# Rework of the opening stage: input and weight load order, first RMS norm, layer-0 modulation in four groups of two blocks, PE filler matmuls, early FFN products, and the constants array split in two

A Trainium2 kernel in Tile, reviewed for correctness before it was run.

## The reference

~~~python
import math
import jax
import jax.numpy as jnp
from jax import lax
import numpy as np
D_MODEL = 1024
BATCH = 1
SEQ = 256
DEPTH = 2
CTX_LEN = 256
GRID_W = 64
HEAD_DIM = 64
ROPE_BASE = 10000.0
Q_BLOCK = 128
EPS = 1e-6
N_MOD = 9
N_BRANCH = 4
BRANCH_W = D_MODEL // 2
A_Q_HEADS = BRANCH_W // HEAD_DIM
A_KV_HEADS = 2
A_GROUP = A_Q_HEADS // A_KV_HEADS
B_CH = BRANCH_W
CONV_W = 31
C_HEADS = BRANCH_W // (2 * HEAD_DIM)
C_V_DIM = 2 * HEAD_DIM
D_GROUPS = 4
D_GROUP_CH = BRANCH_W // D_GROUPS
D_FF = 256 * ((8 * D_MODEL // 3 + 255) // 256)
ATTN_SCALE = HEAD_DIM ** -0.5
IN_SIZES = (A_Q_HEADS * HEAD_DIM, A_KV_HEADS * HEAD_DIM, A_KV_HEADS * HEAD_DIM,
            2 * B_CH,
            C_HEADS * 2 * HEAD_DIM, C_HEADS * 2 * HEAD_DIM, C_HEADS * C_V_DIM,
            D_GROUPS * D_GROUP_CH,
            N_BRANCH * D_MODEL)
IN_COLS = sum(IN_SIZES)
kernel_name = 'hybrid_prefix_dit_block'
def rms_norm(x, g):
    xf = x.astype(jnp.float32)
    y = xf * lax.rsqrt(jnp.mean(xf * xf, axis=-1, keepdims=True) + EPS)
    return (y * g.astype(jnp.float32)).astype(x.dtype)
def layer_norm(x, g, b):
    xf = x.astype(jnp.float32)
    mu = jnp.mean(xf, axis=-1, keepdims=True)
    xc = xf - mu
    var = jnp.mean(xc * xc, axis=-1, keepdims=True)
    return (xc * lax.rsqrt(var + EPS) * g.astype(jnp.float32) + b.astype(jnp.float32)).astype(x.dtype)
def modulate(x, shift, scale):
    return x * (1 + scale) + shift
def adaln(cond, w, b):
    m = jax.nn.silu(cond) @ w + b
    return m.reshape(cond.shape[0], N_MOD, 1, D_MODEL)
def swiglu(x, w1, w3, w2):
    return (jax.nn.silu(x @ w1) * (x @ w3)) @ w2
def half_ffn(h, shift, scale, gate, g, w1, w3, w2):
    n = modulate(rms_norm(h, g), shift, scale)
    return h + 0.5 * gate * swiglu(n, w1, w3, w2)
def split_cols(z):
    offs, acc = [], 0
    for s in IN_SIZES[:-1]:
        acc += s
        offs.append(acc)
    return jnp.split(z, offs, axis=-1)
def axial_rope_tables(n_tokens):
    rows = n_tokens // GRID_W
    row = jnp.broadcast_to(jnp.arange(rows)[:, None], (rows, GRID_W)).reshape(-1).astype(jnp.float32)
    col = jnp.broadcast_to(jnp.arange(GRID_W)[None, :], (rows, GRID_W)).reshape(-1).astype(jnp.float32)
    half = HEAD_DIM // 2
    inv = ROPE_BASE ** (-jnp.arange(0, half, 2, dtype=jnp.float32) / half)
    ang_r = row[:, None] * inv
    ang_c = col[:, None] * inv
    ang = jnp.concatenate([ang_r, ang_r, ang_c, ang_c], axis=-1)
    return jnp.cos(ang), jnp.sin(ang)
def apply_rope(x, cos, sin):
    shape = (x.shape[1],) + (1,) * (x.ndim - 3) + (HEAD_DIM,)
    cos, sin = cos.reshape(shape), sin.reshape(shape)
    x1, x2, x3, x4 = jnp.split(x, 4, axis=-1)
    rot = jnp.concatenate([-x2, x1, -x4, x3], axis=-1)
    return (x * cos + rot * sin).astype(x.dtype)
def blockwise(fn, q, k, v):
    b, s = q.shape[:2]
    nb = s // Q_BLOCK
    qb = jnp.moveaxis(q.reshape((b, nb, Q_BLOCK) + q.shape[2:]), 1, 0)
    out = lax.map(lambda qi: fn(qi, k, v), qb)
    out = jnp.moveaxis(out, 0, 1)
    return out.reshape((b, s) + out.shape[3:])
def gqa_heads(aq, ak, av, qk_g):
    b, t = aq.shape[:2]
    q = rms_norm(aq.reshape(b, t, A_KV_HEADS, A_GROUP, HEAD_DIM), qk_g[0])
    k = rms_norm(ak.reshape(b, t, A_KV_HEADS, HEAD_DIM), qk_g[1])
    v = av.reshape(b, t, A_KV_HEADS, HEAD_DIM)
    return q, k, v
def gqa_attend(q, k, v):
    s = jnp.einsum('bqkgd,btkd->bkgqt', q, k).astype(jnp.float32) * ATTN_SCALE
    p = jax.nn.softmax(s, axis=-1).astype(v.dtype)
    return jnp.einsum('bkgqt,btkd->bqkgd', p, v)
def diff_heads(cq, ck, cv):
    b, t = cq.shape[:2]
    q = cq.reshape(b, t, C_HEADS, 2, HEAD_DIM)
    k = ck.reshape(b, t, C_HEADS, 2, HEAD_DIM)
    v = cv.reshape(b, t, C_HEADS, C_V_DIM)
    return q, k, v
def diff_attend(q, k, v, lam):
    s = jnp.einsum('bqhpd,bthpd->bhpqt', q, k).astype(jnp.float32) * ATTN_SCALE
    p = jax.nn.softmax(s, axis=-1)
    w = (p[:, :, 0] - lam * p[:, :, 1]).astype(v.dtype)
    return jnp.einsum('bhqt,bthe->bqhe', w, v)
def diff_out(o, g, lam_init):
    o = rms_norm(o, g) * (1.0 - lam_init)
    return o.reshape(o.shape[:2] + (BRANCH_W,))
def conv_module(u, conv_w, conv_b, ln_g, ln_b):
    a, g = jnp.split(u, 2, axis=-1)
    y = a * jax.nn.sigmoid(g)
    y = lax.conv_general_dilated(y, conv_w[:, None, :], window_strides=(1,),
                                 padding=[(CONV_W // 2, CONV_W // 2)],
                                 dimension_numbers=('NWC', 'WIO', 'NWC'),
                                 feature_group_count=B_CH) + conv_b
    return jax.nn.silu(layer_norm(y, ln_g, ln_b))
def fourier_mix(u):
    b, t = u.shape[:2]
    z = u.astype(jnp.float32).reshape(b, t, D_GROUPS, D_GROUP_CH)
    f = jnp.fft.fft2(z, axes=(1, 3), norm='ortho').real
    return f.reshape(b, t, BRANCH_W).astype(u.dtype)
def merge(y_a, y_b, y_c, y_d, gate_logits, w_branch, w_out):
    y = jnp.stack([y_a, y_b, y_c, y_d], axis=2)
    proj = jnp.einsum('btnc,ncd->btnd', y, w_branch)
    g = jax.nn.sigmoid(gate_logits.reshape(gate_logits.shape[:2] + (N_BRANCH, D_MODEL)))
    return jnp.einsum('btnd,btnd->btd', g, proj) @ w_out
def token_mixing(n, nc, w_in, qk_norm_a, conv_w, conv_b, conv_ln_g, conv_ln_b,
                 diff_lam, diff_subln_g, w_branch, w_out, lam_init, cos, sin, update_ctx):
    aq, ak, av, bu, cq, ck, cv, du, gl = split_cols(n @ w_in)
    aqc, akc, avc, buc, cqc, ckc, cvc, duc, glc = split_cols(nc @ w_in)
    lp = diff_lam.astype(jnp.float32)
    lam = jnp.exp(jnp.sum(lp[0] * lp[1])) - jnp.exp(jnp.sum(lp[2] * lp[3])) + lam_init
    qa, ka, va = gqa_heads(aq, ak, av, qk_norm_a)
    qa, ka = apply_rope(qa, cos, sin), apply_rope(ka, cos, sin)
    qac, kac, vac = gqa_heads(aqc, akc, avc, qk_norm_a)
    y_a = blockwise(gqa_attend, qa, jnp.concatenate([ka, kac], axis=1), jnp.concatenate([va, vac], axis=1))
    y_a = y_a.reshape(y_a.shape[:2] + (BRANCH_W,))
    qd, kd, vd = diff_heads(cq, ck, cv)
    qd, kd = apply_rope(qd, cos, sin), apply_rope(kd, cos, sin)
    qdc, kdc, vdc = diff_heads(cqc, ckc, cvc)
    y_c = blockwise(lambda qi, k, v: diff_attend(qi, k, v, lam), qd,
                    jnp.concatenate([kd, kdc], axis=1), jnp.concatenate([vd, vdc], axis=1))
    y_c = diff_out(y_c, diff_subln_g, lam_init)
    y_b = conv_module(bu, conv_w, conv_b, conv_ln_g, conv_ln_b)
    y_d = fourier_mix(du)
    y = merge(y_a, y_b, y_c, y_d, gl, w_branch, w_out)
    if not update_ctx:
        return y, None
    y_a_ctx = gqa_attend(qac, kac, vac)
    y_a_ctx = y_a_ctx.reshape(y_a_ctx.shape[:2] + (BRANCH_W,))
    y_c_ctx = diff_out(diff_attend(qdc, kdc, vdc, lam), diff_subln_g, lam_init)
    y_b_ctx = conv_module(buc, conv_w, conv_b, conv_ln_g, conv_ln_b)
    y_d_ctx = fourier_mix(duc)
    y_ctx = merge(y_a_ctx, y_b_ctx, y_c_ctx, y_d_ctx, glc, w_branch, w_out)
    return y, y_ctx
def setup_inputs(seed: int = 0) -> dict:
    key = jax.random.key(seed)
    ks = jax.random.split(key, 21)
    def nrm(k, shape, scale):
        return jax.random.normal(k, shape, jnp.float32) * scale
    return {
        'x': nrm(ks[0], (BATCH, SEQ, D_MODEL), 1.0),
        'c': nrm(ks[1], (BATCH, D_MODEL), 1.0),
        'ctx': nrm(ks[2], (BATCH, CTX_LEN, D_MODEL), 1.0),
        'c_ctx': nrm(ks[3], (D_MODEL,), 1.0),
        'ada_w': nrm(ks[4], (DEPTH, D_MODEL, N_MOD * D_MODEL), 0.5 * D_MODEL ** -0.5),
        'ada_b': nrm(ks[5], (DEPTH, N_MOD * D_MODEL), 0.01),
        'norm_g': 1.0 + nrm(ks[6], (DEPTH, 3, D_MODEL), 0.02),
        'ffn_w1': nrm(ks[7], (DEPTH, 2, D_MODEL, D_FF), D_MODEL ** -0.5),
        'ffn_w3': nrm(ks[8], (DEPTH, 2, D_MODEL, D_FF), D_MODEL ** -0.5),
        'ffn_w2': nrm(ks[9], (DEPTH, 2, D_FF, D_MODEL), D_FF ** -0.5),
        'w_in': nrm(ks[10], (DEPTH, D_MODEL, IN_COLS), D_MODEL ** -0.5),
        'qk_norm_a': 1.0 + nrm(ks[11], (DEPTH, 2, HEAD_DIM), 0.02),
        'conv_w': nrm(ks[12], (DEPTH, CONV_W, B_CH), CONV_W ** -0.5),
        'conv_b': nrm(ks[13], (DEPTH, B_CH), 0.01),
        'conv_ln_g': 1.0 + nrm(ks[14], (DEPTH, B_CH), 0.02),
        'conv_ln_b': nrm(ks[15], (DEPTH, B_CH), 0.01),
        'diff_lam': nrm(ks[16], (DEPTH, 4, HEAD_DIM), 0.1),
        'diff_subln_g': 1.0 + nrm(ks[17], (DEPTH, C_V_DIM), 0.02),
        'w_branch': nrm(ks[18], (DEPTH, N_BRANCH, BRANCH_W, D_MODEL), BRANCH_W ** -0.5),
        'w_out': nrm(ks[19], (DEPTH, D_MODEL, D_MODEL), D_MODEL ** -0.5),
        'final_g': 1.0 + nrm(ks[20], (D_MODEL,), 0.02),
    }
def reference(x, c, ctx, c_ctx, ada_w, ada_b, norm_g, ffn_w1, ffn_w3, ffn_w2, w_in, qk_norm_a,
              conv_w, conv_b, conv_ln_g, conv_ln_b, diff_lam, diff_subln_g, w_branch, w_out, final_g):
    cos, sin = axial_rope_tables(x.shape[1])
    h, hc = x, ctx
    for l in range(DEPTH):
        update_ctx = l < DEPTH - 1
        lam_init = 0.8 - 0.6 * math.exp(-0.3 * l)
        m = adaln(c, ada_w[l], ada_b[l])
        mc = adaln(c_ctx[None, :], ada_w[l], ada_b[l])
        h = half_ffn(h, m[:, 0], m[:, 1], m[:, 2], norm_g[l, 0], ffn_w1[l, 0], ffn_w3[l, 0], ffn_w2[l, 0])
        hc = half_ffn(hc, mc[:, 0], mc[:, 1], mc[:, 2], norm_g[l, 0], ffn_w1[l, 0], ffn_w3[l, 0], ffn_w2[l, 0])
        n = modulate(rms_norm(h, norm_g[l, 1]), m[:, 3], m[:, 4])
        nc = modulate(rms_norm(hc, norm_g[l, 1]), mc[:, 3], mc[:, 4])
        y, y_ctx = token_mixing(n, nc, w_in[l], qk_norm_a[l], conv_w[l], conv_b[l], conv_ln_g[l],
                                conv_ln_b[l], diff_lam[l], diff_subln_g[l], w_branch[l], w_out[l],
                                lam_init, cos, sin, update_ctx)
        h = h + m[:, 5] * y
        h = half_ffn(h, m[:, 6], m[:, 7], m[:, 8], norm_g[l, 2], ffn_w1[l, 1], ffn_w3[l, 1], ffn_w2[l, 1])
        if update_ctx:
            hc = hc + mc[:, 5] * y_ctx
            hc = half_ffn(hc, mc[:, 6], mc[:, 7], mc[:, 8], norm_g[l, 2], ffn_w1[l, 1], ffn_w3[l, 1], ffn_w2[l, 1])
    return rms_norm(h, final_g)
_drawn_inputs = setup_inputs
def setup_inputs(seed=0):
    import zlib
    import numpy as np
    out = dict(_drawn_inputs(seed))
    spreads = {}
    factors = {'ada_b': 3.831,
     'norm_g': 6.366,
     'qk_norm_a': 8.0,
     'conv_b': 30.493,
     'conv_ln_g': 31.728,
     'conv_ln_b': 60.013,
     'diff_lam': 3.535,
     'diff_subln_g': 27.154,
     'final_g': 8.793}
    for name, (base, spread) in spreads.items():
        noise = np.random.default_rng([zlib.crc32(name.encode()), seed]).standard_normal(out[name].shape)
        drawn = base * np.exp(spread * noise) if base else spread * noise
        out[name] = jnp.asarray(drawn.astype(out[name].dtype))
    for name, factor in factors.items():
        out[name] = (out[name] * factor).astype(out[name].dtype)
    return out
~~~

## The kernel before

This version passed the check below.

Parts that the change does not touch are left out, as marked.

~~~python
import math
from contextlib import ExitStack, nullcontext
import numpy as np
import concourse.bacc as bacc
import concourse.bass as bass
import concourse.tile as tile
from concourse import mybir
from concourse.bass_utils import run_bass_kernel_spmd
F32 = mybir.dt.float32
F32R = mybir.dt.float32r
AF = mybir.ActivationFunctionType
ALU = mybir.AluOpType
AX = mybir.AxisListType
E = mybir.EngineType
PSUM = bass.MemoryType.PSUM
L, D, FF = 2, 1024, 2816
DB, FB = D // 128, FF // 128
T = 256
EPS = 1e-6
A_Q, A_K, A_V, B_A, B_G, C_Q, C_K, C_V, D_U, GATE = (
    0, 512, 640, 768, 1280, 1792, 2304, 2816, 3328, 3840)
TAPS = 31
PAD = 15
LAT, CTX, ALL = slice(0, T), slice(T, 2 * T), slice(0, 2 * T)
N_CHUNKS = L * ((2 * 3 * DB * FB + DB * 62 + 16 * DB + 64) // 8 + 72)
def a_cols(j):
    return np.concatenate([np.arange(64 * j, 64 * j + 64), np.arange(256 + 64 * j, 256 + 64 * j + 64)])
SMALL = {}
# ... lines 29 to 36 left out
N_SMALL = _at + 24
CONSTS = {}
# ... lines 39 to 43 left out
N_CONST = _at
EARLY = CONSTS["cos"][0]
def constants():
# ... lines 47 to 55 left out
    ang = np.tile(np.concatenate([row, row, col, col], axis=1).T, (2, 1))
# ... lines 57 to 85 left out
class Chunk:
    def __init__(self, hi, lo):
        self.hi, self.lo = hi, lo
    def __getitem__(self, k):
# ... lines 90 to 92 left out
class Build:
    def __init__(self, nc, tc, es, d):
# ... lines 95 to 97 left out
        pool = lambda name, **kw: es.enter_context(tc.tile_pool(name=name, **kw))
# ... lines 99 to 105 left out
        for i in range(2):
            self.tiny.tile([128, 8], F32, tag="rs", name=f"rs{i}", bufs=2)
        self.tiny.tile([128, 1], F32, tag="warm", name="warm", bufs=1)
        self.lam = [f.tile([128, 4], F32, name=f"lam{l}") for l in range(L)]
        self.eps = f.tile([128, 1], F32, name="eps")
        self.small = f.tile([128, N_SMALL], F32, name="small")
        self.mod = [f.tile([128, 72, 2], F32, name=f"mod{l}") for l in range(L)]
        self.zero = f.tile([128, 32], F32, name="zero")[:, 0:1]
        self.const = f.tile([128, EARLY], F32, name="const")
        self.st = f.tile([128, DB, 32], F32, name="st")
        self.h = f.tile([128, DB, 2 * T], F32, name="h")
        self.nh = f.tile([128, DB, 2 * T], F32R, name="nh")
        self.nl = f.tile([128, DB, 2 * T], F32R, name="nl")
    def sm(self, *key):
        o, w = SMALL[key if len(key) > 1 else key[0]]
        return self.small[:, o:o + w]
    def cst(self, name):
        o, w = CONSTS[name]
        return self.const[:, o:o + w] if o < EARLY else self.late[:, o - EARLY:o - EARLY + w]
    def temp(self, name, n=512):
        return self.tmp.tile([128, n], F32, tag="t", name=name, bufs=4)
    def held(self, name, n=512):
        return self.tmp.tile([128, n], F32, tag="held", name=name, bufs=2)
    def acc(self, name):
        return self.ps.tile([128, 512], F32, tag="acc", name=name, bufs=2)
    def pair(self, name):
        return self.ps.tile([128, 512], F32, tag="pair", name=name, bufs=2)
    def aux(self, name):
        return self.ps.tile([128, 512], F32, tag="aux", name=name, bufs=4)
    def raw(self, desc, pool=None, tag="raw", bufs=3, soon=True):
        i = len(self.order)
        self.order.append(desc)
        r = (pool or self.wp).tile([128, 1024], F32, tag=tag, name=f"{tag}{i}", bufs=bufs)
        with self.tc.high_priority() if soon else nullcontext():
            self.nc.sync.dma_start(out=r, in_=self.d["wst"][i])
        return r
    def cut(self, r, low="vector", pool=None, bufs=3, into=None):
        i = len(self.order)
        with self.tc.high_priority():
            if into is None:
                hi, lo = ((pool or self.wp).tile([128, 8, 128], F32R, tag=n, name=f"{n}{i}", bufs=bufs) for n in ("hi", "lo"))
            else:
                hi, lo = (into[:, c].rearrange("p (a b) -> p a b", a=8) for c in (0, 1))
            hv, lv = (t.rearrange("p a b -> p (a b)") for t in (hi, lo))
            self.nc.scalar.activation(out=hv, in_=r, func=AF.Copy)
            getattr(self.nc, low).tensor_tensor(out=lv, in0=r, in1=hv.bitcast(F32), op=ALU.subtract)
        return Chunk(hi, lo)
    def chunk(self, desc):
        return self.cut(self.raw(desc))
    def columns(self, name, idx, cols):
        return [(name, idx, np.arange(128 * k, 128 * k + 128), cols) for k in range(8)]
    def column(self, name, idx, cols):
        return self.chunk(self.columns(name, idx, cols))
    def mm3(self, out, w, x, start, stop):
        mm = self.nc.tensor.matmul
        mm(out, w[0], x[0], start=start, stop=False)
        mm(out, w[0], x[1], start=False, stop=False)
        mm(out, w[1], x[0], start=False, stop=stop)
    def mm_pair(self, out, w, k, start, stop):
        mm = self.nc.tensor.matmul
        mm(out, w[0], self.nh[:, k], start=start, stop=False)
        mm(out[:, CTX], w[1], self.nh[:, k, LAT], start=False, stop=stop)
    def split(self, hi, lo, src, scale=1.0):
        nc = self.nc
        nc.scalar.activation(out=hi, in_=src, func=AF.Copy, scale=scale)
        if scale == 1.0:
            nc.vector.tensor_tensor(out=lo, in0=src, in1=hi.bitcast(F32), op=ALU.subtract)
        else:
            nc.vector.scalar_tensor_tensor(out=lo, in0=src, scalar=scale, in1=hi.bitcast(F32), op0=ALU.mult,
                                           op1=ALU.subtract)
    def n(self, k, cols):
        return self.nh[:, k, cols], self.nl[:, k, cols]
    def start(self, pool):
        nc, d = self.nc, self.d
        nc.sync.dma_start(out=self.small, in_=d["small"])
        for cols in (LAT, CTX):
            nc.sync.dma_start(out=self.h[:, :, cols], in_=d["h0"][:, :, cols])
        nc.sync.dma_start(out=self.const, in_=d["const"][:, 0:EARLY])
        raw, columns, banks = [], [], {}
        first = [(f"p{n}_{i}", f"ffn_w{n}", i) for i in (0, 1) for n in (1, 3)]
        groups = [range(a, b) for a, b in ((0, 1), (1, 2), (2, 4), (4, 6), (6, 8))]
        loaded = (1, 2, 3, 4, 4)
        for gi, group in enumerate(groups):
            i, n = len(self.order), len(group)
            rows = [(np.arange(128 * k, 128 * k + 128),
                     np.concatenate([m * D + 128 * b + 32 * g + np.arange(32) for g in range(4) for b in group
                                     for m in (0, 1)])) for k in range(DB)]
            pieces = [("ada_w", (0,), r, c[128 * p:128 * p + 128]) for r, c in rows for p in range(2 * n)]
            self.order += [pieces[8 * c:8 * c + 8] for c in range(2 * n)]
            raw.append(pool.tile([128, DB, 256 * n], F32, name=f"adaraw{gi}"))
            with self.tc.high_priority():
                nc.sync.dma_start(out=raw[gi].rearrange("p k f -> p (k f)").rearrange("p (c f) -> p c f", f=1024),
                                  in_=d["wst"][i:i + 2 * n].rearrange("c p f -> p c f"))
            for key, name, i in first[len(columns):loaded[gi]]:
                columns.append(self.raw(self.columns(name, (0, 0), np.arange(128 * i, 128 * i + 128))))
        nc.vector.memset(self.eps, EPS)
        nc.vector.memset(self.zero, 0.0)
        nc.vector.memset(self.st, 0.0)
        nc.scalar.activation(out=self.st[:, :, 0:2], in_=self.sm("cond").rearrange("p (k s) -> p k s", s=2),
                             func=AF.Silu)
        ssum = self.held("ssum")
        for cols in (LAT, CTX):
            q = pool.tile([128, DB, T], F32, tag="q", name=f"q{cols.start}", bufs=1)
            nc.scalar.activation(out=q, in_=self.h[:, :, cols], func=AF.Square)
            nc.vector.tensor_reduce(out=ssum[:, cols], in_=q.rearrange("p b t -> p t b"), axis=AX.X, op=ALU.add)
        turn = self.rstd(ssum, 512, D, "n00")
        done, ready, split = [0] * len(first), 0, 0
        for gi, group in enumerate(groups + [()]):
            n = len(group)
            if n:
                ps = self.aux(f"ada0{gi}")
                for k in range(DB):
                    for g in range(4):
                        nc.tensor.matmul(ps[32 * g:32 * g + 32, 0:64 * n], self.st[:, k, :],
                                         raw[gi][:, k, 64 * n * g:64 * n * (g + 1)], start=k == 0, stop=k == DB - 1)
                if gi == 0:
                    r = turn()
                    parts = [self.norm_parts(0, 0, s, r[:, c]) for s, c in enumerate((LAT, CTX))]
                t = self.temp(f"adat0{gi}", 64 * n)
                nc.vector.transpose(out=t, in_=ps[:, 0:64 * n])
                for m in (0, 1):
                    self.modulated(0, m, t.rearrange("p (b m r) -> p m b r", m=2, r=32)[:, m, :, 0:2],
                                   slice(group[0], group[-1] + 1))
                for b in group:
                    for part in zip(*parts):
                        for f in part:
                            f(b)
            for i in range(split):
                if i not in banks:
                    banks[i] = (self.acc, self.pair)[i % 2](first[i][0])
                for k in range(done[i], ready):
                    self.mm3(banks[i], columns[i][k], self.n(k, ALL), k == 0, k == DB - 1)
                done[i] = ready
            ready += n
            for i in range(split, loaded[gi] if n else 0):
                columns[i] = self.cut(columns[i], pool=pool, bufs=4)
            split = loaded[gi] if n else split
        self.early = {first[i][0]: banks[i] for i in banks}
        c = pool.tile([128, 2, D], F32, tag="q", name="condrow", bufs=1)
        nc.sync.dma_start(out=c, in_=d["cond"])
        nc.scalar.activation(out=c, in_=c, func=AF.Silu)
        self.cond = self.dram.tile([128, 2, D], F32, name="cond", tag="cond", bufs=1)
        nc.sync.dma_start(out=self.cond, in_=c)
    def ada(self, l, m, pool):
        nc = self.nc
        raw, st = [], {}
        def load(k):
            raw.append(self.raw([("ada_w", (l,), np.arange(128 * k, 128 * k + 128),
                                  (m * D + 32 * g + (np.arange(DB) * 128)[:, None] + np.arange(32)[None, :]).ravel())
                                 for g in range(4)], pool, "adaraw", DB - 1, False))
        def step(k):
            if k == 0:
                st["ps"] = self.aux(f"ada{l}{m}")
            for g in range(4):
                nc.tensor.matmul(st["ps"][32 * g:32 * g + 32, 0:256], self.st[:, k, :], raw[k][:, 256 * g:256 * g + 256],
                                 start=k == 0, stop=k == DB - 1)
            if k == 0:
                load(DB - 1)
        def end():
            t = self.temp(f"adat{l}{m}", 256)
            nc.vector.transpose(out=t, in_=st["ps"][:, 0:256])
            self.modulated(l, m, t.rearrange("p (b r) -> p b r", r=32)[:, :, 0:2])
        for k in range(DB - 1):
            load(k)
        return [lambda k=k: step(k) for k in range(DB)], end
    def ada_rows(self, l, ms, cond, products):
        nc = self.nc
        nc.sync.dma_start(out=cond, in_=self.cond)
        def step(m, b):
            r = self.raw([("ada_w.T", (l,), m * D + 128 * b + np.arange(128), np.arange(D))])
            for s in range(2):
                nc.vector.scalar_tensor_tensor(out=products[:, s], in0=r, scalar=1.0, in1=cond[:, s], op0=ALU.mult,
                                               op1=ALU.mult, accum_out=self.mod[l][:, m * DB + b, s:s + 1])
            if b == DB - 1:
                self.modulated(l, m, self.mod[l][:, m * DB:(m + 1) * DB, :])
        return [lambda m=m, b=b: step(m, b) for m in ms for b in range(DB)]
    def modulated(self, l, m, x, blocks=slice(0, DB)):
        nc = self.nc
        n = blocks.stop - blocks.start
        v = self.mod[l][:, m * DB + blocks.start:m * DB + blocks.stop, :]
        wide = lambda a: a[:, blocks].unsqueeze(2).broadcast_to([128, n, 2])
        nc.vector.tensor_tensor(out=v, in0=x, in1=wide(self.sm("ada_b", l)[:, m * DB:(m + 1) * DB]), op=ALU.add)
        if m in (1, 4, 7):
            nc.vector.scalar_tensor_tensor(out=v, in0=v, scalar=1.0,
                                           in1=wide(self.sm("norm_g", l)[:, (m // 3) * DB:(m // 3 + 1) * DB]),
                                           op0=ALU.add, op1=ALU.mult)
        elif m in (2, 8):
            nc.vector.tensor_scalar(out=v, in0=v, scalar1=0.5, scalar2=None, op0=ALU.mult)
    def square(self, b, cols):
        nc = self.nc
        n = cols.stop - cols.start
        if b == 0:
            if cols.start == 0:
                self.ssum = self.held("ssum")
            nc.scalar.activation(out=self.ssum[:, cols], in_=self.h[:, b, cols], func=AF.Square)
            return lambda: None
        s = self.aux(f"sq{b}")
        nc.scalar.activation(out=s[:, 0:n], in_=self.h[:, b, cols], func=AF.Square)
        return lambda: nc.vector.tensor_tensor(out=self.ssum[:, cols], in0=self.ssum[:, cols], in1=s[:, 0:n], op=ALU.add)
    def rstd(self, x, n, count, name, heads=1):
        nc = self.nc
        ps = self.aux(f"{name}_ps")
        nt = n // 128
        m = nt * heads
        for i in range(nt):
            nc.tensor.transpose(ps[:, 128 * i:128 * i + 128], x[:, 128 * i:128 * i + 128], self.cst("ident"))
        r = self.tiny.tile([128, 8], F32, tag="rs", name=f"{name}_s", bufs=2)
        nc.vector.tensor_reduce(out=r[:, 0:m], in_=ps[:, 0:n].rearrange("p (m f) -> p m f", m=m), axis=AX.X, op=ALU.add)
        nc.scalar.activation(out=r[:, 0:m], in_=r[:, 0:m], func=AF.Sqrt, scale=1.0 / count, bias=self.eps)
        nc.vector.reciprocal(out=r[:, 0:m], in_=r[:, 0:m])
        w = self.tmp.tile([128, 512], F32, tag="rstd", name=f"{name}_w", bufs=1)
        nc.vector.tensor_copy(out=w[:, 0:n].rearrange("p (m f) -> p m f", m=m),
                              in_=r[:, 0:m].unsqueeze(2).broadcast_to([128, m, n // m]))
        def turn(ps=ps):
            for i in range(nt):
                nc.tensor.transpose(ps[:, 128 * i:128 * i + 128], w[:, 128 * i:128 * i + 128], self.cst("ident"))
            return ps[:, 0:n]
        return turn
    def norm_parts(self, l, which, s, r, pooled=()):
        nc = self.nc
        cols = (LAT, CTX)[s]
# ... lines 327 to 331 left out
        def start(b):
# ... lines 333 to 337 left out
            else:
                nc.vector.scalar_tensor_tensor(out=t[b], in0=self.h[:, b, cols], scalar=scale, in1=r, op0=ALU.mult,
                                               op1=ALU.mult)
        def high(b):
            if b in pooled:
                nc.scalar.activation(out=self.nh[:, b, cols], in_=t[b], func=AF.Copy)
            else:
                nc.scalar.activation(out=self.nh[:, b, cols], in_=t[b], func=AF.Identity, bias=mods(b)[1])
        def low(b):
            hi, lo = self.nh[:, b, cols], self.nh[:, b, CTX] if (l, which) == (L - 1, 2) else self.nl[:, b, cols]
            if b in pooled:
# ... lines 349 to 368 left out
    def park(self, cols):
        self.parked = self.dram.tile([DB, 128, 512], F32, name="parked", tag="parked", bufs=1)
        for b in range(DB):
            self.nc.sync.dma_start(out=self.parked[b, :, cols], in_=self.h[:, b, cols])
    def project(self, l, m, b, block, n, x, w, h0=None, warm=False):
        p = self.acc(f"pr{l}{m}{b}")
        for k in range(n):
            self.mm3(p[:, 0:w], block(b, k), [t[:, 0:w] for t in x(k)], k == 0, k == n - 1)
            if k == n - 1:
                self.epilogue(l, m, b, p, slice(0, w), h0)()
                if warm:
                    t = self.tiny.tile([128, 1], F32, tag="warm", name="warm", bufs=1)
                    self.nc.scalar.activation(out=t, in_=self.ssum[:, 0:1], func=AF.Sqrt)
            if k % 8 == 7 or k == n - 1:
                yield
    def epilogue(self, l, m, b, p, cols, h0=None):
        h = self.h[:, b]
        for s, c in enumerate((LAT, CTX)):
# ... lines 387 to 389 left out
        return self.square(b, cols)
    def close(self, l, m, last, block, n, x, w, h0s, closing, fill=(), fill_end=None, early=0):
        l2, which, first = closing
        two = lambda i: (self.acc, self.pair) if i < 2 else (self.aux, self.aux)
# ... lines 394 to 448 left out
    def context(self, l, which):
# ... lines 450 to 453 left out
        return [lambda: turn.append(self.norm_rstd(l, which, 1)), norm]
    def halves(self, banks, widths, paired=False):
        alone = not self.after
        if paired:
# ... lines 458 to 472 left out
    def ffn(self, l, j, streams, rounds, closing):
# ... lines 474 to 476 left out
        with self.tc.tile_pool(name=f"ffn{l}{j}", bufs=1) as pool:
            gh = pool.tile([128, FB, w], F32R, name="gh")
            gl = pool.tile([128, FB, w], F32R, name="gl")
            spare = lambda i, name, dt: pool.tile([128, 2, D], dt, tag=f"spare{i}", name=name, bufs=1)
# ... lines 481 to 486 left out
            chunks = {}
            def column(name, i, key, bank):
                if key in early:
                    return early[key]
# ... lines 491 to 524 left out
    def ffn_last(self, l, j):
        nc = self.nc
        with self.tc.tile_pool(name=f"ffn{l}{j}", bufs=1) as pool:
            gh, gl = (pool.tile([128, FB, T], F32R, name=n) for n in ("gh", "gl"))
            row = lambda name: pool.tile([128, D], F32, name=name)
# ... lines 530 to 532 left out
            self.halves(list(early.values()), None, True)
            def column(name, i, key, bank):
                if key in early:
                    return early[key]
# ... lines 537 to 576 left out
            def chunk(k):
                raw = self.raw([("ffn_w2", (l, j), np.arange(128 * k, 128 * k + 128), np.arange(128 * b, 128 * b + 128))
                                for b in range(DB)])
                kept = pool.tile([128, 2, D], F32R, name=f"w2_{k}") if FB - late <= k < FB - 3 else None
# ... lines 581 to 588 left out
            sums = self.tiny.tile([128, 8], F32, tag="rs", name="sums", bufs=2)
            root = self.tiny.tile([128, 8], F32, tag="rs", name="root", bufs=2)
            def residual(t, c, i):
# ... lines 592 to 594 left out
                nc.vector.tensor_tensor(out=v, in0=p, in1=gate[:, c], op=ALU.mult)
                nc.vector.tensor_tensor(out=y, in0=v, in1=y, op=ALU.add)
                nc.scalar.activation(out=v, in_=y, func=AF.Square, accum_out=sums[:, 4 * t + i:4 * t + i + 1])
            def factor(t, n):
                r = root[:, t:t + 1]
                nc.vector.tensor_reduce(out=r, in_=sums[:, 4 * t:4 * t + n], axis=AX.X, op=ALU.add)
                nc.scalar.activation(out=r, in_=r, func=AF.Sqrt, scale=1.0 / D, bias=self.eps)
                nc.vector.reciprocal(out=r, in_=r)
                return r
            def store(t, c):
                nc.sync.dma_start(out=self.d["out"][t, :, c], in_=ht[t][:, c])
            cut = lambda f, n=512: slice(512 * f, 512 * f + n)
            for k in range(FB - late):
                chunk(k)
                for t in range(2):
                    for f in range(2):
                        down(k, t, f)
            for k in range(FB - late, FB):
                chunk(k)
                for f in range(2):
                    down(k, 0, f)
            for f in range(2):
                residual(0, cut(f), f)
            for k in range(FB - late, FB):
                down(k, 1, 0)
            r = factor(0, 2)
            for f in range(2):
                y = ht[0][:, cut(f)]
                nc.vector.scalar_tensor_tensor(out=y, in0=y, scalar=r, in1=gain[:, cut(f)], op0=ALU.mult, op1=ALU.mult)
                store(0, cut(f))
            residual(1, cut(0), 0)
            early_gain = ht[1][:, cut(0)]
            nc.vector.tensor_tensor(out=early_gain, in0=early_gain, in1=gain[:, cut(0)], op=ALU.mult)
            for k in range(FB - late, FB):
                down(k, 1, 1)
            quarters = (slice(512, 768), slice(768, 1024))
            for i, c in enumerate(quarters):
                residual(1, c, 1 + i)
            r = factor(1, 3)
            nc.scalar.activation(out=early_gain, in_=early_gain, func=AF.Copy, scale=r)
            store(1, cut(0))
            y = ht[1][:, cut(1)]
            nc.vector.scalar_tensor_tensor(out=y, in0=y, scalar=r, in1=gain[:, cut(1)], op0=ALU.mult, op1=ALU.mult)
            store(1, cut(1))
    def lambdas(self):
        nc = self.nc
        raw, prod = self.temp("lamraw", 512), self.temp("lamprod", 256)
        nc.sync.dma_start(out=raw, in_=self.d["lam"])
        v = raw.rearrange("p (a b d) -> p a b d", b=2, d=64)
        pv = prod.rearrange("p (a d) -> p a d", d=64)
        nc.vector.tensor_tensor(out=pv, in0=v[:, :, 0], in1=v[:, :, 1], op=ALU.mult)
        for l, lam in enumerate(self.lam):
            init = lambda_init(l)
            nc.vector.tensor_reduce(out=lam[:, 0:2], in_=pv[:, 2 * l:2 * l + 2], axis=AX.X, op=ALU.add)
            nc.scalar.activation(out=lam[:, 0:2], in_=lam[:, 0:2], func=AF.Exp)
            nc.vector.tensor_tensor(out=lam[:, 2:3], in0=lam[:, 1:2], in1=lam[:, 0:1], op=ALU.subtract)
            nc.vector.tensor_scalar(out=lam[:, 2:3], in0=lam[:, 2:3], scalar1=-init, scalar2=None, op0=ALU.add)
            nc.vector.tensor_scalar(out=lam[:, 3:4], in0=self.sm("sub_g", l), scalar1=1.0 - init, scalar2=None,
                                    op0=ALU.mult)
    def mixing_first(self, l):
        return [self.columns("w_in", (l,), np.arange(c, c + 128)) for c in (A_K, A_V, B_G)]
    def mixing(self, l, closing):
        nc = self.nc
        S = 2 if l == 0 else 1
        streams = (0, 1)[:S]
        w = T * S
        cols = slice(0, w)
        with self.tc.tile_pool(name=f"mix{l}", bufs=2) as mp:
            tl = lambda tag, name, bufs, shape=(128, 512), dt=F32: mp.tile(list(shape), dt, tag=tag, name=name,
                                                                            bufs=bufs)
            early = {"ak": self.pair("ak"), "av": self.pair("av"), "bg0": self.acc("bg0")}
            self.late = mp.tile([128, N_CONST - EARLY], F32, name="late", bufs=1)
            self.halves(list(early.values()), (512, 512, w))
            nc.sync.dma_start(out=self.late, in_=self.d["const"][:, EARLY:])
            z = [self.h[:, m, cols] for m in range(DB)]
            self.park(cols)
            y = {}
            def y_tiles(br, i):
                if (br, i) not in y:
                    y[br, i] = (tl("yh", f"yh{br}{i}", 8, (128, w), F32R), tl("yl", f"yl{br}{i}", 8, (128, w), F32R))
                return y[br, i]
            def win(base, n, name, columns=None):
                if name in early:
                    return early[name]
                wk = self.column("w_in", (l,), np.arange(base, base + 128) if columns is None else columns)
                p = self.acc(name)
                for k in range(DB):
                    self.mm3(p[:, 0:n], wk[k], self.n(k, slice(0, n)), k == 0, k == DB - 1)
                return p
            cw = tl("cw", "cw", 1, (128, 4 * TAPS + 4))[:, 0:4 * TAPS].rearrange("p (i k) -> p i k", k=TAPS)
            nc.vector.tensor_scalar(out=cw, in0=self.sm("conv_w", l).rearrange("p (i k) -> p i k", k=TAPS),
                                    scalar1=0.5, scalar2=None, op0=ALU.mult)
            conv_out = [tl(f"cv{i}", f"cv{i}", 1, (128, S, T)) for i in range(4)]
            pads, half = {}, {}
            def b_gate(i):
                p = win(B_G + 128 * i, w, f"bg{i}")
                half[i] = self.temp(f"bth{i}")
                nc.scalar.activation(out=half[i][:, 0:w], in_=p[:, 0:w], func=AF.Tanh, scale=0.5)
            def b_value(i):
# ... lines 694 to 697 left out
                nc.vector.scalar_tensor_tensor(out=yp[:, :, PAD:PAD + T],
                                               in0=half[i][:, 0:w].rearrange("p (s t) -> p s t", t=T), scalar=1.0,
                                               in1=p[:, 0:w].rearrange("p (s t) -> p s t", t=T),
                                               op0=ALU.add, op1=ALU.mult)
                pads[i] = yp
            def taps(i, k0, k1):
                o, yp = conv_out[i], pads[i]
                for k in range(k0, k1):
                    x, wk = yp[:, :, k:k + T], cw[:, i, k:k + 1]
                    if k == 0:
                        nc.vector.tensor_scalar(out=o, in0=x, scalar1=wk, scalar2=self.sm("conv_b", l)[:, i:i + 1],
                                                op0=ALU.mult, op1=ALU.add)
                    else:
                        nc.vector.scalar_tensor_tensor(out=o, in0=x, scalar=wk, in1=o, op0=ALU.mult, op1=ALU.add)
            cn = {}
            def conv_mean():
                o = [t.rearrange("p s t -> p (s t)") for t in conv_out]
                s = self.temp("cs")
                nc.vector.tensor_tensor(out=s[:, 0:w], in0=o[0], in1=o[1], op=ALU.add)
                for i in (2, 3):
                    nc.vector.tensor_tensor(out=s[:, 0:w], in0=s[:, 0:w], in1=o[i], op=ALU.add)
                ps = self.aux("cmean")
                nc.tensor.matmul(ps[:, 0:w], self.cst("ones"), s[:, 0:w], start=True, stop=True)
                s2 = self.held("cs2")
                for i in range(4):
                    nc.vector.scalar_tensor_tensor(out=o[i], in0=ps[:, 0:w], scalar=-1.0 / 512, in1=o[i],
                                                   op0=ALU.mult, op1=ALU.add)
                    if i == 0:
                        nc.scalar.activation(out=s2[:, 0:w], in_=o[i], func=AF.Square)
                    else:
                        q = self.temp(f"csq{i}")
                        nc.scalar.activation(out=q[:, 0:w], in_=o[i], func=AF.Square)
                        nc.vector.tensor_tensor(out=s2[:, 0:w], in0=s2[:, 0:w], in1=q[:, 0:w], op=ALU.add)
                cn["s2"] = s2
            def conv_rstd():
                cn["r"] = self.rstd(cn["s2"][:, 0:w], w, 512, f"cln{l}")
            def conv_turn():
                cn["r"] = cn["r"]()
            def conv_norm(i):
                o = conv_out[i].rearrange("p s t -> p (s t)")
                nc.vector.tensor_tensor(out=o, in0=o, in1=cn["r"], op=ALU.mult)
                nc.gpsimd.tensor_scalar(out=o, in0=o, scalar1=self.sm("ln_g", l)[:, i:i + 1],
                                        scalar2=self.sm("ln_b", l)[:, i:i + 1], op0=ALU.mult, op1=ALU.add)
                t = self.temp(f"cth{i}")
                nc.scalar.activation(out=t[:, 0:w], in_=o, func=AF.Tanh, scale=0.5)
# ... lines 743 to 781 left out
            HALF = ((slice(0, 64), slice(64, 128)), (slice(64, 128), slice(0, 64)))
# ... lines 783 to 802 left out
            def qk_normed(p, n, g, name):
# ... lines 804 to 806 left out
                turn = self.rstd(s[:, 0:n], n, 64, name, 2)
                def finish():
                    nc.vector.scalar_tensor_tensor(out=t[:, 0:n], in0=t[:, 0:n], scalar=g, in1=turn(), op0=ALU.mult,
                                                   op1=ALU.mult)
# ... lines 811 to 935 left out
            def gate(br, m):
                p = win(GATE + br * D + 128 * m, w, f"g{br}{m}")
                gates[br, m] = tl("gate", f"gt{br}{m}", 3, (128, w))
                nc.scalar.activation(out=gates[br, m], in_=p[:, 0:w], func=AF.Tanh, scale=0.5)
            def branch(br, m2, first):
                rows = (lambda k: a_cols(k)) if br == 0 else (lambda k: np.arange(128 * k, 128 * k + 128))
                ch = self.chunk([("w_branch", (l, br), rows(k), np.arange(128 * m, 128 * m + 128))
                                 for m in (m2, m2 + 1) for k in range(4)])
                for m in (m2, m2 + 1):
# ... lines 945 to 950 left out
                    if not first:
                        nc.gpsimd.tensor_tensor(out=z[m], in0=t, in1=z[m], op=ALU.add)
            def finish(ms):
                for m in ms:
                    self.split(self.nh[:, m, cols], self.nl[:, m, cols], z[m], 0.5)
            def merge(br, first=False, last=False):
                out = [(8, lambda m=m: gate(br, m)) for m in range(3)]
                for m2 in range(0, DB, 2):
# ... lines 959 to 998 left out
            b_value(0)
            turn()
            for k in range(0, DB, 2):
                c_v(k)
# ... lines 1003 to 1012 left out
            def b_block(i):
                return [(8, lambda: b_gate(i)), (8, lambda: b_value(i))]
            gates_first = merge(3, first=True)
            fourier = [(8, lambda: f_columns(0))] + [four(g, lambda g=g: f_columns(g + 1)) for g in range(3)]
            fourier.append(four(3, gates_first.pop(0)[1]))
            at1, at2 = 2 * nconv + 2, 3 * nconv
            spread(fourier + gates_first[:6] + b_block(2) + gates_first[6:] + [(8, lambda: c_q(0)), (8, lambda: c_k(0))],
                   side_a, conv[:at1])
            spread(b_block(3) + merge(0), side_c, conv[at1:at2])
            spread(merge(2), conv[at2:] + conv_tail)
            spread(merge(1, last=True) + [(8, lambda b=b: out_proj(b)) for b in range(last[0])])
            fill, fill_end = self.ada(1, 8, mp) if l == 1 else ((), None)
            for f in fill[:1]:
                f()
            for b in last:
                fetch(b)
            self.close(l, 5, last, block, DB, mixed, w, h0, closing, fill[1:], fill_end)
    def run(self):
        nc = self.nc
        self.region = self.tc.manual_schedule(engines={E.PE, E.DVE, E.Activation, E.Pool, E.SP})
        self.region.__enter__()
        with self.tc.tile_pool(name="first", bufs=1) as pool:
            self.start(pool)
        self.region.__exit__(None, None, None)
        self.ffn(0, 0, (0, 1), (0, range(2, 9)), (0, 1, self.mixing_first(0)))
# ... lines 1038 to 1042 left out
def small_params(a):
    out = np.zeros((128, N_SMALL), np.float32)
    def put(key, v):
        o, w = SMALL[key]
        out[:, o:o + w] = v
    fm = lambda v: v.reshape(-1, 128).T
    for l in range(L):
        put(("ada_b", l), fm(a["ada_b"][l]))
        put(("norm_g", l), fm(a["norm_g"][l].reshape(-1)))
        put(("conv_w", l), a["conv_w"][l].reshape(TAPS, 4, 128).transpose(2, 1, 0).reshape(128, -1))
        put(("conv_b", l), fm(a["conv_b"][l]))
        put(("ln_g", l), fm(a["conv_ln_g"][l]))
        put(("ln_b", l), fm(a["conv_ln_b"][l]))
        put(("qk_g", l), np.concatenate([a["qk_norm_a"][l], a["qk_norm_a"][l]], axis=1).T)
        put(("sub_g", l), a["diff_subln_g"][l][:, None])
    put("final_g", fm(a["final_g"]))
    put("cond", np.stack([a["c"][0].reshape(8, 128).T, a["c_ctx"].reshape(8, 128).T], axis=2).reshape(128, 16))
    return out
def kernel(**inputs):
    a = {k: np.asarray(v) for k, v in inputs.items()}
    nc = bacc.Bacc("TRN2", target_bir_lowering=False, num_devices=1)
    fm = lambda v: v.T.reshape(8, 128, -1).transpose(1, 0, 2)
    arrays = {
        "h0": np.ascontiguousarray(np.concatenate([fm(a["x"][0]), fm(a["ctx"][0])], axis=2)),
        "small": small_params(a),
        "const": constants(),
        "cond": np.ascontiguousarray(np.broadcast_to(np.stack([a["c"][0], a["c_ctx"]])[None], (128, 2, D))),
        "gain": np.ascontiguousarray(np.broadcast_to(a["final_g"][None], (128, D))),
        "lam": np.ascontiguousarray(np.broadcast_to(a["diff_lam"].reshape(1, -1), (128, 512))),
    }
    d = {n: nc.dram_tensor(n, v.shape, F32, kind="ExternalInput").ap() for n, v in arrays.items()}
    d["wst"] = nc.dram_tensor("wst", (N_CHUNKS, 128, 1024), F32, kind="ExternalInput").ap()
    d["out"] = nc.dram_tensor("out", (2, 128, D), F32, kind="ExternalOutput").ap()
    with tile.TileContext(nc) as tc, ExitStack() as es:
        b = Build(nc, tc, es, d)
        b.run()
    assert len(b.order) == N_CHUNKS
    wst = np.empty((N_CHUNKS, 128, 1024), np.float32)
    for i, desc in enumerate(b.order):
        at = 0
        for name, idx, rows, cols in desc:
            m = a[name[:-2]][idx].T if name.endswith(".T") else a[name][idx]
            if rows[-1] - rows[0] == len(rows) - 1:
                part = m[rows[0]:rows[-1] + 1][:, cols]
            else:
                part = m[rows][:, cols]
            wst[i, :, at:at + len(cols)] = part
            at += len(cols)
    arrays["wst"] = wst
    r = run_bass_kernel_spmd(nc, [arrays], core_ids=[0])
    out = r.results[0]["out"]
    return out.reshape(1, T, D)
~~~

## The change

The opening stage is reordered so that its first products start sooner. The hidden state arrives first, in four DMAs, and its squares are summed block by block as it lands. The modulation weights come in four equal groups of two blocks, interleaved with the first four FFN columns. High and low weight cuts, normalisation and products are placed by hand within the manual schedule. Spare matmuls into a scratch bank keep the PE active during waits, a dummy Sqrt pulls the activation table load forward, and the constants become two contiguous DRAM arrays.

~~~diff
--- before.py
+++ after.py
@@ -176,73 +176,129 @@
     def n(self, k, cols):
         return self.nh[:, k, cols], self.nl[:, k, cols]
     def start(self, pool):
         nc, d = self.nc, self.d
-        nc.sync.dma_start(out=self.small, in_=d["small"])
-        for cols in (LAT, CTX):
-            nc.sync.dma_start(out=self.h[:, :, cols], in_=d["h0"][:, :, cols])
-        nc.sync.dma_start(out=self.const, in_=d["const"][:, 0:EARLY])
-        raw, columns, banks = [], [], {}
         first = [(f"p{n}_{i}", f"ffn_w{n}", i) for i in (0, 1) for n in (1, 3)]
-        groups = [range(a, b) for a, b in ((0, 1), (1, 2), (2, 4), (4, 6), (6, 8))]
-        loaded = (1, 2, 3, 4, 4)
-        for gi, group in enumerate(groups):
-            i, n = len(self.order), len(group)
+        raw, columns, ready, banks = [], [], [], {}
+        def load_group(gi):
+            i = len(self.order)
             rows = [(np.arange(128 * k, 128 * k + 128),
-                     np.concatenate([m * D + 128 * b + 32 * g + np.arange(32) for g in range(4) for b in group
-                                     for m in (0, 1)])) for k in range(DB)]
-            pieces = [("ada_w", (0,), r, c[128 * p:128 * p + 128]) for r, c in rows for p in range(2 * n)]
-            self.order += [pieces[8 * c:8 * c + 8] for c in range(2 * n)]
-            raw.append(pool.tile([128, DB, 256 * n], F32, name=f"adaraw{gi}"))
-            with self.tc.high_priority():
-                nc.sync.dma_start(out=raw[gi].rearrange("p k f -> p (k f)").rearrange("p (c f) -> p c f", f=1024),
-                                  in_=d["wst"][i:i + 2 * n].rearrange("c p f -> p c f"))
-            for key, name, i in first[len(columns):loaded[gi]]:
-                columns.append(self.raw(self.columns(name, (0, 0), np.arange(128 * i, 128 * i + 128))))
+                     np.concatenate([m * D + 128 * b + 32 * g + np.arange(32) for g in range(4)
+                                     for b in (2 * gi, 2 * gi + 1) for m in (0, 1)])) for k in range(DB)]
+            pieces = [("ada_w", (0,), r, c[128 * p:128 * p + 128]) for r, c in rows for p in range(4)]
+            self.order += [pieces[8 * c:8 * c + 8] for c in range(4)]
+            raw.append(pool.tile([128, DB, 512], F32, tag="adaraw", name=f"adaraw{gi}", bufs=4))
+            nc.sync.dma_start(out=raw[gi].rearrange("p k f -> p (k f)").rearrange("p (c f) -> p c f", f=1024),
+                              in_=d["wst"][i:i + 4].rearrange("c p f -> p c f"))
+        def load_column():
+            _, name, i = first[len(columns)]
+            columns.append(self.raw(self.columns(name, (0, 0), np.arange(128 * i, 128 * i + 128))))
+        with self.tc.high_priority():
+            for b in range(0, DB, 2):
+                nc.sync.dma_start(out=self.h[:, b:b + 2], in_=d["h0"][:, b:b + 2])
+            nc.sync.dma_start(out=self.const, in_=d["early"])
+            nc.sync.dma_start(out=self.small, in_=d["small"])
+            load_group(0)
+            load_column()
+            load_column()
+            load_group(1)
+            load_column()
+            load_group(2)
+            load_group(3)
+            load_column()
         nc.vector.memset(self.eps, EPS)
         nc.vector.memset(self.zero, 0.0)
         nc.vector.memset(self.st, 0.0)
+        ssum = self.held("ssum")
+        for b in range(DB):
+            q = ssum if b == 0 else pool.tile([128, 2 * T], F32, tag="q", name=f"q{b}", bufs=3)
+            nc.scalar.activation(out=q, in_=self.h[:, b], func=AF.Square)
+            if b:
+                nc.vector.tensor_tensor(out=ssum, in0=ssum, in1=q, op=ALU.add)
         nc.scalar.activation(out=self.st[:, :, 0:2], in_=self.sm("cond").rearrange("p (k s) -> p k s", s=2),
                              func=AF.Silu)
-        ssum = self.held("ssum")
-        for cols in (LAT, CTX):
-            q = pool.tile([128, DB, T], F32, tag="q", name=f"q{cols.start}", bufs=1)
-            nc.scalar.activation(out=q, in_=self.h[:, :, cols], func=AF.Square)
-            nc.vector.tensor_reduce(out=ssum[:, cols], in_=q.rearrange("p b t -> p t b"), axis=AX.X, op=ALU.add)
-        turn = self.rstd(ssum, 512, D, "n00")
-        done, ready, split = [0] * len(first), 0, 0
-        for gi, group in enumerate(groups + [()]):
-            n = len(group)
-            if n:
-                ps = self.aux(f"ada0{gi}")
-                for k in range(DB):
-                    for g in range(4):
-                        nc.tensor.matmul(ps[32 * g:32 * g + 32, 0:64 * n], self.st[:, k, :],
-                                         raw[gi][:, k, 64 * n * g:64 * n * (g + 1)], start=k == 0, stop=k == DB - 1)
-                if gi == 0:
-                    r = turn()
-                    parts = [self.norm_parts(0, 0, s, r[:, c]) for s, c in enumerate((LAT, CTX))]
-                t = self.temp(f"adat0{gi}", 64 * n)
-                nc.vector.transpose(out=t, in_=ps[:, 0:64 * n])
+        warm = self.tiny.tile([128, 1], F32, tag="warm", name="warm", bufs=1)
+        nc.scalar.activation(out=warm, in_=self.eps, func=AF.Sqrt)
+        spin = self.aux("spin")
+        def busy(n, w=None, x=None):
+            for _ in range(n):
+                nc.tensor.matmul(spin[:, 0:128], self.cst("ones") if w is None else w,
+                                 self.cst("ident") if x is None else x, start=True, stop=True)
+        def modulation(gi):
+            ps = self.aux(f"ada0{gi}")
+            for k in range(DB):
+                for g in range(4):
+                    nc.tensor.matmul(ps[32 * g:32 * g + 32, 0:128], self.st[:, k, :],
+                                     raw[gi][:, k, 128 * g:128 * (g + 1)], start=k == 0, stop=k == DB - 1)
+            def finish():
+                t = self.temp(f"adat0{gi}", 128)
+                nc.vector.transpose(out=t, in_=ps[:, 0:128])
                 for m in (0, 1):
                     self.modulated(0, m, t.rearrange("p (b m r) -> p m b r", m=2, r=32)[:, m, :, 0:2],
-                                   slice(group[0], group[-1] + 1))
-                for b in group:
-                    for part in zip(*parts):
-                        for f in part:
-                            f(b)
-            for i in range(split):
-                if i not in banks:
-                    banks[i] = (self.acc, self.pair)[i % 2](first[i][0])
-                for k in range(done[i], ready):
-                    self.mm3(banks[i], columns[i][k], self.n(k, ALL), k == 0, k == DB - 1)
-                done[i] = ready
-            ready += n
-            for i in range(split, loaded[gi] if n else 0):
-                columns[i] = self.cut(columns[i], pool=pool, bufs=4)
-            split = loaded[gi] if n else split
+                                   slice(2 * gi, 2 * gi + 2))
+            return finish
+        def normalise(gi):
+            for turn in zip(*parts):
+                for b in (2 * gi, 2 * gi + 1):
+                    for f in turn:
+                        f(b)
+        def high():
+            i = len(ready)
+            ready.append(Chunk(*(pool.tile([128, 8, 128], F32R, tag=n, name=f"{n}f{i}", bufs=4) for n in ("hi", "lo"))))
+            nc.scalar.activation(out=ready[i].hi.rearrange("p a b -> p (a b)"), in_=columns[i], func=AF.Copy)
+        def low(i):
+            hv, lv = (t.rearrange("p a b -> p (a b)") for t in (ready[i].hi, ready[i].lo))
+            nc.vector.tensor_tensor(out=lv, in0=columns[i], in1=hv.bitcast(F32), op=ALU.subtract)
+        def products(columns, blocks):
+            for b in blocks:
+                for i in columns:
+                    if i not in banks:
+                        banks[i] = (self.acc, self.pair)[i % 2](first[i][0])
+                    self.mm3(banks[i], ready[i][b], self.n(b, ALL), b == 0, b == DB - 1)
+        busy(14, self.h[:, 2, 0:128], self.h[:, 2, 128:256])
+        turn = self.rstd(ssum, 512, D, "n00")
+        busy(4)
+        finish = modulation(0)
+        r = turn()
+        parts = [self.norm_parts(0, 0, s, r[:, c]) for s, c in enumerate((LAT, CTX))]
+        (nt, nh, nl), both = [lambda b, fs=fs: [f(b) for f in fs] for fs in zip(*parts)], (0, 1)
+        high()
+        finish()
+        for b in both:
+            nt(b)
+        nh(0)
+        high()
+        nh(1)
+        nl(0)
+        low(0)
+        busy(6)
+        products((0,), (0,))
+        nl(1)
+        low(1)
+        busy(2)
+        finish = modulation(1)
+        products((0,), (1,))
+        products((1,), (0, 1))
+        high()
+        finish()
+        low(2)
+        normalise(1)
+        products((2,), (0, 1))
+        finish = modulation(2)
+        products((0, 1, 2), (2, 3))
+        finish()
+        normalise(2)
+        products((0, 1, 2), (4,))
+        finish = modulation(3)
+        products((0, 1, 2), (5,))
+        high()
+        low(3)
+        finish()
+        normalise(3)
+        products((3,), range(6))
+        products(range(4), (6, 7))
         self.early = {first[i][0]: banks[i] for i in banks}
-        c = pool.tile([128, 2, D], F32, tag="q", name="condrow", bufs=1)
+        c = pool.tile([128, 2, D], F32, tag="adaraw", name="condrow", bufs=4)
         nc.sync.dma_start(out=c, in_=d["cond"])
         nc.scalar.activation(out=c, in_=c, func=AF.Silu)
         self.cond = self.dram.tile([128, 2, D], F32, name="cond", tag="cond", bufs=1)
         nc.sync.dma_start(out=self.cond, in_=c)
@@ -664,9 +720,9 @@
                                                                             bufs=bufs)
             early = {"ak": self.pair("ak"), "av": self.pair("av"), "bg0": self.acc("bg0")}
             self.late = mp.tile([128, N_CONST - EARLY], F32, name="late", bufs=1)
             self.halves(list(early.values()), (512, 512, w))
-            nc.sync.dma_start(out=self.late, in_=self.d["const"][:, EARLY:])
+            nc.sync.dma_start(out=self.late, in_=self.d["late"])
             z = [self.h[:, m, cols] for m in range(DB)]
             self.park(cols)
             y = {}
             def y_tiles(br, i):
@@ -1064,9 +1120,10 @@
     fm = lambda v: v.T.reshape(8, 128, -1).transpose(1, 0, 2)
     arrays = {
         "h0": np.ascontiguousarray(np.concatenate([fm(a["x"][0]), fm(a["ctx"][0])], axis=2)),
         "small": small_params(a),
-        "const": constants(),
+        "early": np.ascontiguousarray(constants()[:, 0:EARLY]),
+        "late": np.ascontiguousarray(constants()[:, EARLY:]),
         "cond": np.ascontiguousarray(np.broadcast_to(np.stack([a["c"][0], a["c_ctx"]])[None], (128, 2, D))),
         "gain": np.ascontiguousarray(np.broadcast_to(a["final_g"][None], (128, D))),
         "lam": np.ascontiguousarray(np.broadcast_to(a["diff_lam"].reshape(1, -1), (128, 512))),
     }
~~~

## The check

The check is the build for the chip, then a run in the instruction-level simulator with its race detector on. The run must end, and the outputs must be finite and agree with the reference within bounds. The ways it can end:

A. it passes
B. a data race: two accesses to the same memory (SBUF, PSUM or DRAM) that nothing orders, a PSUM bank conflict among them
C. a semaphore race: a wait that different increments can meet, or an increment or clear that is not ordered with a wait and can change what the wait sees
D. deadlock or hang: instructions wait on each other for ever, whether the build finds the cycle, the simulator stops, or the run times out
E. NaN or inf turns up in an output or on the way
F. wrong values: finite, but they differ from the reference by more than the check allows
G. a read of memory that was never written or still holds another tile's data, or an access out of bounds
H. the build refuses the kernel: no space, an operand or instruction that the hardware rules do not allow, or a check of the builder such as low-precision accumulation
I. the chip stops the program with an error

## The review, before the run

**Slots and deadlock.** The region fixes engine order, so slot counts come first.
- `raw` has 3 slots and four columns are loaded before any reader. The fourth DMA waits for column 0's `high()` and `low(0)`. Neither needs anything behind that DMA on SP. The old code had the same pattern.
- `adaraw` has 4 slots for four groups. `condrow` is a fifth user and needs group 0 released, which follows `modulation(0)`.
- `aux` has 4 slots: `spin`, `n00_ps`, `ada00`, `ada01`. By `modulation(2)`, `spin` is finished (last use `busy(2)`) and `finish()` has consumed `ada00`. `n00_ps` must live until `normalise(3)`, leaving three slots for the rest. The old version also kept it through five groups, so allocation is from a free pool and not strict rotation.
- `acc` and `pair` hold two banks each, taken in order by columns 0 to 3.
- Temps have 4 slots. `nt(0)`, `nt(1)` hold four norm temporaries after `adat00`. The fifth allocation waits for `adat00`, whose readers in `modulated` come earlier on DVE. `normalise(1..3)` repeats this: one transpose tile, then four. It fits exactly, provided the hidden `start(b)` takes one `temp` per stream and `low` takes none.
- `q` has 3 slots, written by ACT and drained by DVE in order. `hi` and `lo` have 4 slots for four tiles.

**SBUF space.** Old pool: 64 KiB raw, 8 KiB `q`, 32 KiB cuts. New pool: 4×16 KiB, 3×2 KiB, 32 KiB. It is slightly smaller.

**Product coverage.**
- Column 0 takes blocks 0, 1, (2,3), 4, 5, (6,7).
- Columns 1 and 2 take (0,1), (2,3), 4, 5, (6,7).
- Column 3 takes `range(6)` and then (6,7).
- Each bank sees block 0 first, with `start`, and block 7 last, with `stop`; no block is missed or repeated.
- Each product follows its `high()`, `low(i)` and `normalise` in code, so no read precedes its write.

**Layout.** A group has 4·2·2·32 = 512 columns per k. Piece 4k+p lands at k·512+128p, which matches `[128, DB, 512]`. Quadrant g's slice `128*g:128*(g+1)` is ordered (b, m, 32), matching `"p (b m r) -> p m b r"`. Four groups of four chunks give 16, the old total, so the `N_CHUNKS` assertion and the `wst` indices hold.

**PSUM bits.** `spin` is always written with `start=True` and never read. A later tile in its bank begins with `start` in each quadrant. Accumulation groups open together are in different banks or quadrants. The Trainium skill's PSUM page says `first_mm` clears bits per bank and quadrant, which suits the four g groups.

**Races and uninitialised reads.** Filler operands are `self.h[:, 2, ...]`, filled by the second DMA, and constants from `d["early"]`. `warm` reads `eps` after its memset. `st` is cleared before Silu writes two columns. All are tracked tiles; no manual semaphore is used. PE overwriting `spin` is in program order.

**Numerics.** The first Square writes `ssum` and seven adds follow, giving the same per-partition sum as the old reduction. The high/low cut uses the same arithmetic and F32R outputs as `cut`.

**Python.** `(nt, nh, nl)` needs three functions from `norm_parts`; `start`, `high` and `low` are visible. `finish` keeps its own `ps` and `gi` per call. Both visible uses of `d["const"]` were replaced.

**Least trusted place.** `self.cst("ones")` inside `busy` runs before `self.late` exists, so "ones" must lie before "cos" in `CONSTS`. That table is not shown; the only other visible use, in `conv_mean`, comes after `late` is allocated. A small constant beside "ident" is the natural layout, but no shown line proves it. The exact fit of the four temps comes next.

Chances: A 0.86, B 0.02, C 0.01, D 0.04, E 0.01, F 0.02, G 0.01, H 0.03, I 0.00.

Forecast: A.

## The result

The version passed the check. It also gave the right result on a Trainium2 chip.

## Why

The change is mostly a new order, so the pass rests on slots, coverage and chunk layout.

**`aux` bank held through all four groups.** `rstd` leaves its result in `n00_ps`. The norm parts read that bank through `in1=r` up to `normalise(3)`. Six `aux` tiles share four slots: `spin`, `n00_ps` and the four `ada0{gi}` tiles. By `modulation(2)`, `busy(2)` has made the last use of `spin` and `finish()` has consumed `ada00`. By `modulation(3)` a further modulation bank has been consumed. The old code also held `n00_ps` through its groups and passed, which agrees with allocation from a free pool. One more long-lived `aux` tile would leave less room. Calling the transposes late, after later modulations were placed, could close a cycle (not run).

**Column slots.** `raw` has `bufs=3`, and the fourth `load_column()` is placed last on SP within the opening load block. The waiter, the fourth column's DMA, stands earlier in the code than its releasers, `high()` and `low(0)`. Of the loads, the printed lines show those two needing column 0, group 0, the constants, the small parameters and `h`, all ahead of that DMA on SP. Had all four columns been loaded before `load_group(0)`, the fourth DMA would wait for `low(0)`. `low(0)` comes after `finish()` on DVE, and `finish()` needs group 0, whose DMA would then sit behind on the same queue. That is a cycle (not run).

**Temps.** If the left-out start of `norm_parts` takes one `temp` per block and stream, `normalise` takes four before its lows, and `temp` has `bufs=4`. The transposed modulation tile is read earlier on DVE, in `modulated`, so it frees its slot. Normalising three blocks phase by phase would take six. The fifth start would then wait for a low, which stands later in the same DVE stream if the left-out low runs on DVE (not run).

**Products.** Columns 0, 1 and 2 each visit blocks 0 to 7 once. Column 3 does so through `range(6)` and `(6, 7)`. So `b == 0` starts each bank and `b == DB - 1` stops it. Every `products` call follows the `high()`, `low(i)` and normalisation it reads. `products((0, 1, 2), (2, 3))`, for example, comes after `normalise(1)`. A call placed ahead of the normalisation of its blocks would read `nh` or `nl` before their writes (not run).

**Modulation layout.** Pieces run k, then g. Each g holds 128 columns in the order block, m, 32. This matches both `raw[gi][:, k, 128 * g:128 * (g + 1)]` and the rearrangement `"p (b m r) -> p m b r"`. Four groups append 16 chunks, as did the old five, so `assert len(b.order) == N_CHUNKS` still holds. A swapped b and m would have given finite wrong modulation (not run).

**PSUM groups.** The four g outputs share a bank and start separately, but on different 32-partition quadrants. The Trainium skill's PSUM page gives the clearing of the written bits as one bank by the quadrants written. `spin` is never read.

**Constants.** `busy` uses `cst("ones")` before the first visible assignment of `self.late`. The build went through, so "ones" lies before `EARLY`, unless a left-out line sets `late` earlier.

The evidence does not settle the exact number of temps in the left-out lines. It also does not show whether the filler matmuls or the early `Sqrt` save time, since no timing is printed.

## On a chip

A simulator pass alone does not show what the chip's written bits and engine timing will do. The skill's PSUM page says the chip raises no error when one accumulation group clears another's bits, so only a comparison of outputs can show it. Here that comparison was made on a Trainium2 chip and came out right; whether the filler matmuls raise the PE clock rests on nothing shown.

## The review in hindsight

The forecast was right, and the deciding step was the slot count for `aux`. The review saw that `n00_ps` "must live until `normalise(3)`". It used the earlier passing version to establish that "allocation is from a free pool and not strict rotation". Under strict rotation the sixth `aux` tile would have needed the slot of `n00_ps`, so this step separated a pass from a deadlock.

The temp count, "four norm temporaries after `adat00`", was stated with its condition on the left-out lines. That was proper, because the fit has no slack under that condition. The product coverage and the piece layout were worked out with numbers and agree with the code.

The least trusted place, `cst("ones")` before `late`, was a fair choice: no printed line placed "ones" in the table, and the build's success now supports the review's reading. No step of the review turned out wrong.

## What to carry to other kernels

When a hand-scheduled stage is reordered, list for each tag the tiles alive at once, and for each allocation that must wait, check that its releaser needs nothing queued behind the waiter on the same engine. An earlier passing version in which strict rotation would have needed the slot of a tile still in use is good evidence of how slots are handed out. When accumulation is spread over several calls, tabulate the blocks per bank, so that one start, one stop and every block between them are seen. When weights are repacked, follow one piece from its column list through the DMA view to the operand slice.
